# A change to a kernel

A Trainium2 kernel in Tile. Each change is traced through the code before it is run; then its result is given, and at the end why.

## The inputs

From the reference program:

~~~python
D_MODEL = 1024
BATCH = 1
SEQ = 1024
DEPTH = 1
MLA_HEADS = 8
QK_NOPE_DIM = 64
QK_ROPE_DIM = 32
QK_HEAD_DIM = QK_NOPE_DIM + QK_ROPE_DIM
V_HEAD_DIM = 64
Q_LORA_RANK = 384
KV_LORA_RANK = 256
ROPE_THETA = 10000.0
Q_BLOCK = 128
RWKV_HEADS = 8
RWKV_HEAD_DIM = 64
RWKV_DIM = RWKV_HEADS * RWKV_HEAD_DIM
DECAY_LORA = 64
AAA_LORA = 64
GATE_LORA = 128
GN_EPS = RWKV_HEAD_DIM * 1e-5
MLA_COLS = Q_LORA_RANK + KV_LORA_RANK + QK_ROPE_DIM
RWKV_COLS = 3 * RWKV_DIM + DECAY_LORA + AAA_LORA + GATE_LORA
GATE_COLS = 2 * D_MODEL
IN_COLS = MLA_COLS + RWKV_COLS + GATE_COLS
D_FF = 4 * D_MODEL
PLE_DIM = 256
RMS_EPS = 1e-6
kernel_name = "hybrid_mla_rwkv7_gated_block"
_first_inputs = setup_inputs
_narrow_inputs = setup_inputs
~~~

The reference program's inputs, by name, type and shape:

~~~text
x: float32 [1, 1024, 1024]
p: float32 [1, 1, 1024, 256]
positions: int32 [1, 1024]
g_mix: float32 [1, 1024]
w_in: float32 [1, 1024, 4512]
g_q_a: float32 [1, 384]
w_uq: float32 [1, 384, 768]
g_kv_a: float32 [1, 256]
w_ukv: float32 [1, 256, 1024]
w_o_mla: float32 [1, 512, 1024]
mu_rwkv: float32 [1, 1792]
w0: float32 [1, 512]
w2: float32 [1, 64, 512]
a0: float32 [1, 512]
a2: float32 [1, 64, 512]
g2: float32 [1, 128, 512]
k_k: float32 [1, 512]
k_a: float32 [1, 512]
r_k: float32 [1, 8, 64]
ln_x_w: float32 [1, 512]
ln_x_b: float32 [1, 512]
w_o_rwkv: float32 [1, 512, 1024]
w_out: float32 [1, 1024, 1024]
g_ffn: float32 [1, 1024]
w_ffn_up: float32 [1, 1024, 4096]
w_ffn_down: float32 [1, 4096, 1024]
g_ple: float32 [1, 1024]
w_ple_gate: float32 [1, 1024, 1024]
w_ple_proj: float32 [1, 256, 1024]
g_final: float32 [1024]
~~~

## The kernel

This version passes the check below. Parts that the changes do not touch are left out, as marked.

~~~python
import math
from contextlib import ExitStack
import numpy as np
import concourse.bass as bass
import concourse.tile as tile
from concourse import mybir
from concourse.masks import make_identity
from concourse._compat import with_exitstack
F32 = mybir.dt.float32
F32R = mybir.dt.float32r
BF16 = mybir.dt.bfloat16
I32 = mybir.dt.int32
AF = mybir.ActivationFunctionType
ALU = mybir.AluOpType
AX = mybir.AxisListType
PSUM = bass.MemoryType.PSUM
DRAM = bass.MemoryType.DRAM
P = 128
D = 1024
S = 1024
NB = D // P
H = 8
NOPE = 64
ROPE = 32
QKD = NOPE + ROPE
VD = 64
QR = 384
KVR = 256
RD = 512
MLA_COLS = QR + KVR + ROPE
RWKV_COLS = 3 * RD + 256
G0 = MLA_COLS + RWKV_COLS
DFF = 4096
PLE = 256
RMS_EPS = 1e-6
GN_EPS = 64 * 1e-5
EXPH = math.exp(-0.5)
CH = 64
NCH = S // CH
GT = 128
NG = S // GT
MAGIC = 1.5 * 2.0**23
NEG = -1e30
WR = 3
T_EARLY = 210
T_LATE = 600
T_MAIN = 308
T_PROJ = 4
EV = 3
ORDER = (0, 1, 2, 3)
V0 = 1
T_REST = 40
RV0 = 2
DEBUG = {}
def rope_columns():
    f = (np.float32(10000.0) ** (-np.arange(16, dtype=np.float32) / np.float32(16))).astype(np.float32)
    p = np.arange(P)
    cos = p < 96
    sign = np.where(cos | (p % 32 >= 16), 1.0, -1.0)
    return np.stack([f[p % 16], sign, np.where(cos, math.pi / 2, 0.0)], 1).astype(np.float32)
@with_exitstack
def tile_block(
    ctx, tc, x, p, positions, g_mix, w_in, g_q_a, w_uq, g_kv_a, w_ukv, w_o_mla,
    mu_rwkv, w0, w2, a0, a2, g2, k_k, k_a, r_k, ln_x_w, ln_x_b, w_o_rwkv,
    w_out, g_ffn, w_ffn_up, w_ffn_down, g_ple, w_ple_gate, w_ple_proj, g_final, freq, out,
):
    nc = tc.nc
    V, A, T, G = nc.vector, nc.scalar, nc.tensor, nc.gpsimd
    names = iter(range(10**7))
    x, out = x[0], out[0]
    p = p[0, 0]
    w_in, w_uq, w_ukv, w_o_mla = w_in[0], w_uq[0], w_ukv[0], w_o_mla[0]
    w2, a2, g2, w_o_rwkv, w_out = w2[0], a2[0], g2[0], w_o_rwkv[0], w_out[0]
    w_up, w_down, w_pg, w_pp = w_ffn_up[0], w_ffn_down[0], w_ple_gate[0], w_ple_proj[0]
    cp = ctx.enter_context(tc.tile_pool(name="const", bufs=1))
    wp = ctx.enter_context(tc.tile_pool(name="wts", bufs=2))
    psq = {}
    LOH = (slice(0, 64), slice(64, 128))
    dp = ctx.enter_context(tc.tile_pool(name="scratch", bufs=1, space=DRAM))
    def nm(s):
        return f"{s}_{next(names)}"
    def pool(stack, name, space=None):
        kw = {} if space is None else {"space": space}
        return stack.enter_context(tc.tile_pool(name=name, bufs=1, reuse_waits="tile", **kw))
    def psd(shape=(P, 2, 512), s="psd"):
        return psq["p"].tile(list(shape), F32, tag="psd", bufs=psq["nd"], name=nm(s))
    def psa(shape=(P, 512), s="psa"):
        return psq["p"].tile(list(shape), F32, tag="psa", bufs=2, name=nm(s))
    def pss(shape=(P, 2, 512), s="pss"):
        return psq["p"].tile(list(shape), F32, tag="pss", bufs=2, name=nm(s))
    def scratch(shape, s):
        return dp.tile(list(shape), F32, tag=s, name=s)
    def dbg(name, ap):
        if name in DEBUG:
            nc.sync.dma_start(DEBUG[name], ap)
    p0 = ctx.enter_context(ExitStack())
    psq["p"], psq["nd"] = pool(p0, "ps0", PSUM), 3
    def load_w(W, r0, kb, c0, cw):
        raw = wp.tile([P, kb, cw], F32, tag="wr", bufs=WR, name=nm("wr"))
        nc.sync.dma_start(raw, W[r0:r0 + kb * P, c0:c0 + cw].rearrange("(k q) c -> q k c", q=P))
        return raw
    col = {}
    def load_params(rows, q, name):
        n = sum(e[2] for e in rows)
        prow = cp.tile([n, P], F32, name=f"prow_{name}")
        pc = cp.tile([P, n], F32, name=f"pc_{name}")
        at = 0
        for key, ap, k in rows:
            if key == "r_k":
                ap = ap.rearrange("(j h) n -> j (h n)", h=2)
            else:
                ap = ap.rearrange("(j q) -> j q", q=P)
            q.dma_start(prow[at:at + k], ap)
            col[key] = (pc, at)
            at += k
        return prow, pc, n
    def param_columns(prow, pc, n):
        ps = psa(s="pps")
        T.transpose(out=ps[:, :n], in_=prow, identity=ident[:n, :n])
        V.tensor_copy(pc, ps[:, :n])
    def pcol(name, j=0, n=1):
        pc, at = col[name]
        return pc[:, at + j:at + j + n]
    xst = ctx.enter_context(ExitStack())
    xp = pool(xst, "xslots")
    def xslot(i, dt=F32R, s="xs"):
        return xp.tile([P, S], dt, tag=f"x{i}", name=nm(s))
    s0 = ctx.enter_context(ExitStack())
    tp = pool(s0, "st0")
    def ta(s="ta"):
        return tp.tile([P, S], F32, tag="ta", bufs=13, name=nm(s))
    xts, kraw = [], []
    for tb in range(NB):
        xts.append(ta("xt"))
        nc.sync.dma_start(xts[tb], x[tb * P:(tb + 1) * P, :])
        if tb in (1, 3):
            kraw.append(load_w(w_in, 0, NB, MLA_COLS + RD + len(kraw) * P, P))
    ident = cp.tile([P, P], F32, name="ident")
    make_identity(nc, ident)
    param_columns(*load_params([("g_mix", g_mix[0], 8)], nc.scalar, "mix"))
    warm = cp.tile([P, 1], F32, name="warm")
    V.memset(warm, 1.0)
    A.activation(warm, warm, AF.Sqrt)
    identb = cp.tile([P, P], BF16, name="identb")
    make_identity(nc, identb)
    cmask = cp.tile([P, P], BF16, name="cmask")
    G.memset(cmask, 0.0)
    G.affine_select(out=cmask, in_=cmask, pattern=[[-1, P]], compare_op=ALU.is_ge, fill=NEG, base=0, channel_multiplier=1)
    m_incl = cp.tile([P, CH], F32, name="m_incl")
    m_strict = cp.tile([P, CH], F32, name="m_strict")
# ... lines 151 to 155 left out
    scanm = cp.tile([P, 8 * CH], F32, name="scanm")
    V.memset(scanm, 1.0)
    V.memset(scanm.rearrange("p (c t) -> p c t", t=CH)[:, :, 0:1], 0.0)
    blk = cp.tile([P, P], F32, name="blk")
# ... lines 160 to 162 left out
    ones = cp.tile([P, P], F32, name="ones")
# ... lines 164 to 167 left out
    def rms_rstd(pool, ss, n, eps, w):
        v = pool.tile([P, w], F32, name=nm("rv"), tag=f"rv{w}")
        s = pool.tile([P, w], F32, name=nm("rs"), tag=f"rs{w}")
        r = pool.tile([P, w], F32, name=nm("rr"), tag=f"rr{w}")
        V.tensor_scalar(v, ss, 1.0 / n, eps, ALU.mult, ALU.add)
        A.activation(s, v, AF.Sqrt)
        V.reciprocal(r, s)
        V.tensor_tensor(s, r, r, ALU.mult)
        V.tensor_tensor(s, s, v, ALU.mult)
        V.tensor_scalar(s, s, -0.5, 1.5, ALU.mult, ALU.add)
        V.tensor_tensor(r, r, s, ALU.mult)
        return r
    def split_w(views, kb, m):
        wh = wp.tile([P, kb, m], F32R, tag="wh", bufs=2, name=nm("wh"))
        wl = wp.tile([P, kb, m], F32R, tag="wl", bufs=2, name=nm("wl"))
        for dst, src in views:
            A.copy(dst(wh), src)
            V.tensor_tensor(dst(wl), src, dst(wh).bitcast(F32), ALU.subtract)
        return wh, wl
    def mm_steps(acc, wh, wl, kb, rh, rl):
        for wt, rr in ((wh, (rh, rl)), (wl, (rh,))):
            for k in range(kb):
                for ri, r in enumerate(rr):
                    for h in range(2):
                        T.matmul(acc[:, h, :], lhsT=wt[:, k, :], rhs=r[k][:, h * 512:h * 512 + 512],
                                 start=wt is wh and k == 0 and ri == 0, stop=wt is wl and k == kb - 1)
                yield 0.43 * len(rr)
    def mm_cols(acc, wh, wl, kb, rh, rl, sl):
        for wt, rr in ((wh, (rh, rl)), (wl, (rh,))):
            for k in range(kb):
                for ri, r in enumerate(rr):
                    T.matmul(acc, lhsT=wt[:, k, :], rhs=r[k][:, sl], start=wt is wh and k == 0 and ri == 0, stop=wt is wl and k == kb - 1)
    def flat(t):
        return t.rearrange("q h c -> q (h c)")
    def dense(W, r0, kb, c0, ncols, rh, rl, evac, chunk=128, m0=0, hold=0, mid=None):
        held = []
        for c in range(c0, c0 + ncols, chunk):
            cw = min(chunk, c0 + ncols - c)
            raw = load_w(W, r0, kb, c, cw)
            for m in range(0, cw, P):
                wh, wl = split_w([(lambda t: t, raw[:, :, m:m + P])], kb, P)
                acc = psd()
                yield from mm_steps(acc, wh, wl, kb, rh, rl)
                held.append((m0 + (c - c0 + m) // P, acc))
                if len(held) == hold:
                    mid()
                if len(held) >= hold:
                    hold = 0
                    for e in held:
                        evac(*e)
                    held = []
    def run(g):
        for _ in g:
            pass
    def chainit(*gens):
        for g in gens:
            yield from g
    def lazy(f):
        yield from f()
    def weave(streams, lead=False):
        live = [[g, t, 0.0] for g, t in streams]
        head = live[0]
        while live:
            s = min(live, key=lambda e: e[2] / e[1])
            try:
                c = next(s[0])
            except StopIteration:
                live.remove(s)
                if lead and s is head:
                    return
                continue
            s[2] += c
            yield c
    def col_stats(pool, sq, dst_ps, c):
        for tb in range(NB):
            T.matmul(dst_ps[:, tb * c[1] + c[0]:tb * c[1] + c[0] + 1], lhsT=sq[:, tb * P:(tb + 1) * P], rhs=ones[:, 0:1], start=True, stop=True)
    def bcast_tokens(pool, r, dst, i):
        ps = psa(s="rT")
        T.transpose(out=ps[:NB, :P], in_=r, identity=ident)
        t = pool.tile([NB, P], F32, tag="rT", bufs=1, name=nm("rT"))
        V.tensor_copy(t, ps[:NB, :P])
        nc.sync.dma_start(row_d[i].rearrange("o (b q) -> (o b) q", q=P), t)
        nc.sync.dma_start(dst, row_d[i].broadcast_to([P, S]))
    def sumsq_rstd(pool, tot, n, dst, i):
        st = psa(s="st")
        col_stats(pool, tot, st, (0, 1))
        bcast_tokens(pool, rms_rstd(pool, st[:, :NB], n, RMS_EPS, NB), dst, i)
    def add_square(tt, acc, i, b):
        if i == 0:
            acc[0] = tt("ssq")
            A.activation(acc[0], b, AF.Square)
        else:
            t = tt("sq")
            A.activation(t, b, AF.Square)
            V.tensor_tensor(acc[0], acc[0], t, ALU.add)
    def split_act(src, hi, lo, scale=None):
        if scale is None:
            A.copy(hi, src)
            V.tensor_tensor(lo, src, hi.bitcast(F32), ALU.subtract)
        else:
            A.activation(hi, src, AF.Copy, scale=scale)
            V.scalar_tensor_tensor(lo, src, scale, hi.bitcast(F32), ALU.mult, ALU.subtract)
    rkv_d = scratch([3, RD, S], "rkv_d")
    sa_d = scratch([2, RD, S], "sa_d")
    cum_d = scratch([RD, S], "cum_d")
    ah_d = scratch([NG, P, 8 * CH], "ah_d")
    bh_d = scratch([NG, P, 8 * CH], "bh_d")
    row_d = scratch([4, 1, S], "row_d")
    lat_d = scratch([5, P, S], "lat_d")
    kpr_d = scratch([64, S], "kpr_d")
    g_d = scratch([RD, S], "g_d")
    gate_d = scratch([2 * D, S], "gate_d")
    yb_d = scratch([2, RD, S], "yb_d")
    l_d = scratch([NCH, 4, 4, 32, CH], "l_d")
    xt_d = scratch([2, P, 1024], "xt_d")
    kh_d = scratch([RD, S], "kh_d")
    def fm(d, g):
        return d.rearrange("(j q) t -> q j t", q=P)[:, :, g * GT:(g + 1) * GT]
    def c8(t):
        return t.rearrange("q j (c t) -> q (j c) t", t=CH)
    def f2(t):
        return t.rearrange("q j t -> q (j t)")
    xh = [xslot(2 * i, F32R, "xh") for i in range(NB)]
    xl = [xslot(2 * i + 1, F32R, "xl") for i in range(NB)]
    with s0:
        ss = cp.tile([P, NB], F32, name="ssx")
        omu = cp.tile([P, 14], F32, name="omu")
        kws = [split_w([(lambda t: t, raw)], NB, P) for raw in kraw]
        kacc = [psd(s="k") for _ in range(2)]
        for q in range(4):
            two = range(2 * q, 2 * q + 2)
            for tb in two:
                junk = tp.tile([P, S], F32, tag="junk", bufs=2, name=nm("junk"))
# ... lines 301 to 308 left out
            for f in range(0, NB, 2):
# ... lines 310 to 313 left out
                for i in range(2):
                    split_act(pt[:, i * 256:i * 256 + 256], xh[f + i][:, sl], xl[f + i][:, sl], pcol("g_mix", f + i))
            for u in range(2):
                mm_cols(flat(kacc[u])[:, sl], *kws[u], NB, xh, xl, sl)
        param_columns(*rest)
        V.tensor_scalar(omu, pcol("mu", 0, 14), -1.0, 1.0, ALU.mult, ALU.add)
        def shift(m, acc, dst):
            A.activation(dst, flat(acc), AF.Copy, scale=omu[:, m:m + 1])
            V.scalar_tensor_tensor(dst[:, 1:], flat(acc)[:, :-1], pcol("mu", m), dst[:, 1:], ALU.mult, ALU.add)
        selc = tp.tile([P, 4, H], F32, name="selc")
# ... lines 324 to 326 left out
        selr = tp.tile([P, 4, H], F32R, name="selr")
# ... lines 328 to 330 left out
        selt = tp.tile([64, 4, P], F32R, name="selt")
        A.copy(selt.rearrange("q j t -> q (j t)"), zero[:, :4 * P])
        rns = tp.tile([64, S], F32R, name="rns")
# ... lines 334 to 341 left out
        def pair(s):
            return [tp.tile([P, S], F32R, tag="lohi", bufs=4, name=nm(s)) for _ in range(2)]
        def evac_k(j, acc):
            z = kz[j] = ta("kz")
            shift(4 + j, acc, z)
            nc.sync.dma_start(rkv_d[1, j * P:(j + 1) * P, :], z)
            sq = ta("ksq")
            A.activation(sq, z, AF.Square, scale=pcol("k_k", j))
            hi, lw = pair("ksq")
            split_act(sq, hi, lw)
            for h in range(2):
                hs = slice(h * 512, h * 512 + 512)
                for i, t in enumerate((hi, lw)):
                    T.matmul(nps[h][:H], lhsT=selr[:, j, :], rhs=t[:, hs], start=j == 0 and i == 0, stop=j == 3 and i == 1)
# ... lines 356 to 358 left out
        def evac_lo(m, acc):
            z = ta("zs")
            shift(12 + m, acc, z)
            if m == 0:
                A.activation(z[0:64], z[0:64], AF.Tanh)
                for n, (r, o) in enumerate((LOH, LOH[::-1])):
                    t = tp.tile([P, S], F32R, name=f"lora{n}")
# ... lines 366 to 368 left out
            else:
                A.activation(z, z, AF.Sigmoid)
                lora_in[2] = pair("lo")
                split_act(z, *lora_in[2])
        run(dense(w_in, 0, NB, MLA_COLS + 3 * RD, 256, xh, xl, evac_lo))
        run(dense(w_in, 0, NB, MLA_COLS + RD + 2 * P, 2 * P, xh, xl, evac_k, m0=2))
        lraw = tp.tile([P, 3, RD], F32, name="lraw")
        for h in range(2):
# ... lines 377 to 379 left out
        lw_h = tp.tile([P, 3, RD], F32R, name="lw_h")
        lw_l = tp.tile([P, 3, RD], F32R, name="lw_l")
# ... lines 382 to 412 left out
        V.tensor_tensor(rns[32:32 + H], rn, rns[0:H].bitcast(F32), ALU.subtract)
        def evac_rv(m, acc):
            w, j = (0, m) if m < 4 else (2, m - 4)
            z = src["z"]()
            shift(4 * w + j, acc, z)
            nc.sync.dma_start(rkv_d[w, j * P:(j + 1) * P, :], z)
        src = {"z": lambda: ta("zs")}
        run(dense(w_in, 0, NB, MLA_COLS, RV0 * P, xh, xl, evac_rv))
        for j in range(4):
            acc = psd(s="nb")
            for h in range(2):
                T.matmul(acc[:, h, :], lhsT=selt[0:32 + H, j, :], rhs=rns[0:32 + H, h * 512:h * 512 + 512], start=True, stop=True)
            V.scalar_tensor_tensor(kz[j], kz[j], pcol("k_k", j), flat(acc), ALU.mult, ALU.mult)
            nc.sync.dma_start(kh_d[j * P:(j + 1) * P, :], kz[j])
    p0.close()
    with ExitStack() as wk:
        psq["p"], psq["nd"] = pool(wk, "psA", PSUM), 2
        psx = psq["p"]
        mp = pool(wk, "cols")
        def t4(s="t4"):
            return mp.tile([P, S], F32, tag="t4", bufs=2, name=nm(s))
        src["gt"] = lambda: t4("gt")
        src["z"] = lambda: t4("zs")
        def evac_gate(m, acc):
            t = src["gt"]()
            A.copy(t, flat(acc))
            nc.sync.dma_start(gate_d[m * P:(m + 1) * P, :], t)
        cq, sqt = {}, {}
        def te(s):
            return src["early"].tile([P, S], F32, tag="te", bufs=6, name=nm(s))
        def evac_c(m, acc):
            cq[m] = te("cq")
            A.copy(cq[m], flat(acc))
            w = m >= 3
            if m in (0, 3):
                sqt[w] = te("ssq")
                A.activation(sqt[w], cq[m], AF.Square)
            else:
                sq = t4("sq")
                A.activation(sq, cq[m], AF.Square)
                V.tensor_tensor(sqt[w], sqt[w], sq, ALU.add)
        def norm_latent(ms, n, g, i):
            rb = te("rb")
            sumsq_rstd(src["early"], sqt[ms[0] >= 3], n, rb, i)
            for i, m in enumerate(ms):
                V.scalar_tensor_tensor(cq[m], cq[m], pcol(g, i), rb, ALU.mult, ALU.mult)
                nc.sync.dma_start(lat_d[m], cq[m])
            yield 1
        def kpe_raw():
            raw = load_w(w_in, 0, NB, QR + KVR, ROPE)
            wh, wl = split_w([(lambda t, i=i: t[:, :, i * 32:i * 32 + 32], raw) for i in range(3)]
                             + [(lambda t: t[:, :, 96:112], raw[:, :, 16:32]), (lambda t: t[:, :, 112:128], raw[:, :, 0:16])], NB, P)
            acc = psd(s="kpe")
            yield from mm_steps(acc, wh, wl, NB, xh, xl)
            t = te("kpr")
            A.copy(t[64:128], flat(acc)[64:128])
            nc.sync.dma_start(kpr_d, t[64:128])
        def until(g, cost):
            done = 0.0
            while done < cost:
                c = next(g, None)
                if c is None:
                    return
                done += c
                yield c
        def latent_cols():
            q = dense(w_in, 0, NB, 0, QR, xh, xl, evac_c)
            yield from dense(w_in, 0, NB, QR, KVR, xh, xl, evac_c, m0=3)
            yield from until(q, 12)
            yield from norm_latent((3, 4), KVR, "g_kv", 0)
            yield from q
            yield from kpe_raw()
            yield from norm_latent((0, 1, 2), QR, "g_q", 1)
        main = chainit(
            latent_cols(),
            dense(w_in, 0, NB, MLA_COLS + RV0 * P, RD - RV0 * P, xh, xl, evac_rv, m0=RV0),
            dense(w_in, 0, NB, MLA_COLS + 2 * RD, RD, xh, xl, evac_rv, m0=4),
            dense(w_in, 0, NB, G0, 2 * D, xh, xl, evac_gate))
        bp = pool(wk, "wkv")
        state, grp = {}, {}
        def t2k(s, dt=F32):
            return bp.tile([P, 4, GT], dt, tag="t2k", bufs=9, name=nm(s))
        def cbc(name):
            return pcol(name, 0, 4).unsqueeze(2).to_broadcast([P, 4, GT])
        blkr = bp.tile([P, 4, P], F32, name="blkr")
        for j in range(4):
            V.tensor_scalar(blkr[:, j, :], blk, pcol("r_k", j), None, ALU.mult)
        mts = [bp.tile([P, 32, CH], F32, name=f"mt{b}") for b in range(2)]
        for mt in mts:
            for h in range(2):
                G.memset(mt[h * 64 + 32:h * 64 + 64, :, 0:32], 0.0)
        with ExitStack() as rg:
            ep = src["early"] = pool(rg, "early")
            def early(g):
                sw, k, a, e1, e2, ah = (t2k(n) for n in ("sw", "k", "a", "e1", "e2", "ah"))
                for t, d in ((sw, sa_d[0]), (k, kh_d), (a, sa_d[1])):
                    nc.sync.dma_start(t, fm(d, g))
                V.tensor_tensor_scan(f2(sw), scanm, f2(sw), 0.0, ALU.mult, ALU.add)
                nc.sync.dma_start(fm(cum_d, g), sw)
                A.activation(e1, sw, AF.Exp, scale=-EXPH)
                A.activation(e2, sw, AF.Exp, scale=EXPH)
                V.scalar_tensor_tensor(c8(ah)[:, :, 1:], c8(k)[:, :, 1:], -1.0, c8(e1)[:, :, :-1], ALU.mult, ALU.mult)
                V.tensor_scalar(c8(ah)[:, :, 0:1], c8(k)[:, :, 0:1], -1.0, None, ALU.mult)
                nc.sync.dma_start(ah_d[g], f2(ah))
                V.tensor_tensor(a, a, k, ALU.mult)
                V.tensor_tensor(a, a, e2, ALU.mult)
                nc.sync.dma_start(bh_d[g], f2(a))
                yield 2
                for c in range(2):
                    ps = psa((P, 4, CH), s="L")
                    for j in range(4):
                        for h in range(2):
                            R = LOH[h]
                            T.matmul(ps[R, j, :], lhsT=c8(a)[R, 2 * j + c, :], rhs=c8(ah)[R, 2 * j + c, :], start=True, stop=True)
                    lt = ep.tile([P, 4, CH], F32, tag="lt", bufs=3, name=nm("lt"))
                    A.copy(lt, ps)
                    nc.sync.dma_start(l_d[2 * g + c].rearrange("j u s t -> (u s) j t"), lt)
                yield 1.5
            def inverse(b):
                U = ep.tile([P, 32, 32], F32, tag="U", bufs=1, name=nm("U"))
                for u in range(4):
                    nc.sync.dma_start(U[u * 32:(u + 1) * 32],
                                      l_d[b * 8:(b + 1) * 8, :, u].rearrange("c j s t -> (c j) s t")[:, :, (u % 2) * 32:(u % 2) * 32 + 32])
                X = ep.tile([P, 32, 32], F32, tag="X", bufs=1, name=nm("X"))
                Xf = X.rearrange("q a b -> q (a b)")
                V.memset(Xf, 0.0)
                V.memset(Xf[:, 0:1024:33], 1.0)
                pr = ep.tile([P, 1024], F32, tag="prd", bufs=1, name=nm("prd"))
                for t in range(1, 32):
                    pv = pr[:, :t * t].rearrange("q (a b) -> q a b", b=t)
                    V.tensor_tensor(pv, X[:, 0:t, 0:t], U[:, 0:t, t].unsqueeze(1).to_broadcast([P, t, t]), ALU.mult)
                    V.tensor_reduce(X[:, 0:t, t], pv, AX.X, ALU.add)
                    if t % 4 == 0:
                        yield t * 0.25
                nc.sync.dma_start(xt_d[b], Xf)
                mt = mts[b]
                for u in range(4):
                    k = u % 2
                    nc.sync.dma_start(mt[u * 32:u * 32 + 32, :, k * 32:k * 32 + 32],
                                      xt_d[b, u * 32:(u + 1) * 32].rearrange("c (a t) -> a c t", a=32))
                x0 = ep.tile([P, 32, 32], F32, tag="x0", bufs=1, name=nm("x0"))
                lr = ep.tile([P, 32, 32], F32, tag="lr", bufs=1, name=nm("lr"))
                for h in range(2):
                    nc.sync.dma_start(lr[h * 64:h * 64 + 32], l_d[b * 8:(b + 1) * 8, :, 2 * h].rearrange("c j s t -> s (c j) t")[:, :, 32:64])
                xc = ep.tile([P, 32, 32], F32, tag="prd", bufs=1, name=nm("xc"))
                for h in range(2):
                    Rt = slice(h * 64, h * 64 + 32)
                    A.copy(xc[Rt], mt[Rt, :, 0:32])
                    V.transpose(x0[Rt].rearrange("q a b -> q (a b)"), xc[Rt].rearrange("q a b -> q (a b)"))
                yield 3
                for c in range(8):
                    y2 = psa((P, 4, CH), s="y2")
                    for j in range(4):
                        for h in range(2):
                            Rt, Rb = slice(h * 64, h * 64 + 32), slice(h * 64 + 32, h * 64 + 64)
                            T.matmul(y2[Rb, j, 0:32], lhsT=lr[Rt, c * 4 + j, :], rhs=x0[Rt, c * 4 + j, :], start=True, stop=True)
                    ys = ep.tile([P, 4, 32], F32, tag="y2s", bufs=2, name=nm("y2s"))
                    for h in range(2):
                        Rb = slice(h * 64 + 32, h * 64 + 64)
                        A.copy(ys[Rb], y2[Rb, :, 0:32])
                    for j in range(4):
                        for h in range(2):
                            Rt, Rb = slice(h * 64, h * 64 + 32), slice(h * 64 + 32, h * 64 + 64)
                            T.matmul(y2[Rt, j, 32:64], lhsT=ys[Rb, j, :], rhs=mt[Rb, c * 4 + j, 32:64], start=True, stop=True)
                    for h in range(2):
                        Rt = slice(h * 64, h * 64 + 32)
                        A.copy(mt[Rt, c * 4:c * 4 + 4, 32:64], y2[Rt, :, 32:64])
                    yield 1
            first = chainit(*(early(g) for g in range(4)))
            second = chainit(weave([(inverse(0), 40), (chainit(*(early(g) for g in range(4, 8))), 22)]), inverse(1))
            run(weave([(chainit(first, second), T_EARLY), (main, T_MAIN)], lead=True))
        with ExitStack() as rg:
            kp = pool(rg, "late")
            def pre(g):
                cum, k, a, r, v = (t2k(n) for n in ("cum", "k", "a", "r", "v"))
                q3 = kp.tile([P, 3, 8, CH], F32, tag="q3", bufs=3, name=nm("q3"))
                sh = kp.tile([P, 8, 2, CH], F32, tag="sh", bufs=1, name=nm("sh"))
                nc.sync.dma_start(cum, fm(cum_d, g))
                nc.sync.dma_start(a, fm(sa_d[1], g))
                nc.sync.dma_start(k, fm(rkv_d[1], g))
                nc.sync.dma_start(r, fm(rkv_d[0], g))
                for h in range(2):
                    R = LOH[h]
                    nc.sync.dma_start(q3[R, h].rearrange("q a t -> q (a t)"), ah_d[g, R])
                    nc.sync.dma_start(sh[R, :, h], bh_d[g, R].rearrange("q (a t) -> q a t", t=CH))
                nc.sync.dma_start(v, fm(rkv_d[2], g))
                e1 = t2k("e1")
                A.activation(e1, cum, AF.Exp, scale=-EXPH)
                A.activation(cum, cum, AF.Exp, scale=EXPH)
                e2 = cum
                V.scalar_tensor_tensor(a, a, -1.0, cbc("k_a"), ALU.add, ALU.mult)
                V.scalar_tensor_tensor(a, a, 1.0, k, ALU.add, ALU.mult)
                for h in range(2):
                    R = LOH[h]
                    V.tensor_tensor(sh[R, :, 1 - h], c8(a)[R], c8(e2)[R], ALU.mult)
                yield 2
                V.tensor_tensor(q3[:, 2], c8(r), c8(e1), ALU.mult)
                V.tensor_tensor(r, r, a, ALU.mult)
                bo = psa((P, 4, GT), s="bo")
                for j in range(4):
                    T.matmul(bo[:, j, :], lhsT=blkr[:, j, :], rhs=r[:, j, :], start=True, stop=True)
                bv = kp.tile([P, 4, GT], F32, tag="bv", bufs=3, name=nm("bv"))
                V.tensor_tensor(bv, v, bo, ALU.mult)
                st = kp.tile([P, 8, 2, CH], F32, tag="st", bufs=2, name=nm("st"))
                dc = kp.tile([P, 8], F32, tag="dc", bufs=3, name=nm("dc"))
                A.copy(dc, c8(e1)[:, :, CH - 1])
                V.tensor_tensor(st.rearrange("q a b t -> q a (b t)"), sh.rearrange("q a b t -> q a (b t)"),
                                dc.unsqueeze(2).to_broadcast([P, 8, 2 * CH]), ALU.mult)
                grp[g] = dict(q3=q3, st=st, dc=dc, bv=bv)
                yield 2
                for c in range(2):
                    ar = kp.tile([P, 8, CH], F32, tag="ar", bufs=4, name=nm("ar"))
                    for h in range(2):
                        R, O = LOH[h], LOH[1 - h]
                        ps = psa((P, 4, P), s="sc")
                        for j in range(4):
                            T.matmul(ps[:, j, :], lhsT=sh[R, 2 * j + c].rearrange("q b t -> q (b t)"),
                                     rhs=q3[R, h:3:2 - h, 2 * j + c, :], start=True, stop=True)
                        V.tensor_tensor(ar[:, h * 4:h * 4 + 4], ps[:, :, CH:], m_incl.unsqueeze(1).to_broadcast([P, 4, CH]), ALU.mult)
                        V.tensor_tensor(q3[O, h, c:8:2, :], ps[O, :, 0:CH], m_strict[O].unsqueeze(1).to_broadcast([64, 4, CH]), ALU.mult)
                    grp[g][c] = ar
                    yield 2
            def new_w():
                return kp.tile([P, 2, 4, CH], F32, tag="W", bufs=2, name=nm("W"))
            def chain(ci):
                g, c = divmod(ci, 2)
                G_ = grp[g]
                q3, st, dc, ar = G_["q3"], G_["st"], G_["dc"], G_[c]
                mt, mc = mts[ci // 8], (ci % 8) * 4
                if c == 0:
                    v = kp.tile([P, 4, GT], F32, tag="v2", bufs=1, name=nm("v2"))
                    nc.sync.dma_start(v, fm(rkv_d[2], g))
                    state["v"] = v
                    state["yc"] = kp.tile([P, 2, 4, CH], F32, tag="yc", bufs=2, name=nm("yc"))
                    state["ys"] = kp.tile([P, 8], F32, tag="ysum", bufs=2, name=nm("ys"))
                v, W = state["v"], state["W"]
                pv = psa((P, 4, CH), s="vT")
                for j in range(4):
                    for h in range(2):
                        R, O = LOH[h], LOH[1 - h]
                        T.matmul(pv[O, j, :], lhsT=v[R, j, c * CH:(c + 1) * CH], rhs=ident[R, R], start=True, stop=True)
                for h in range(2):
                    O = LOH[1 - h]
                    A.copy(W[O, h], pv[O])
                pb = psa((P, 4, P), s="bk")
                for j in range(4):
                    T.transpose(out=pb[:, j, :], in_=st[:, 2 * j + c].rearrange("q b t -> q (b t)"), identity=ident)
                bk = kp.tile([P, 4, P], F32, tag="bk", bufs=2, name=nm("bk"))
                A.copy(bk, pb)
                dt = kp.tile([P, 4, CH], F32, tag="dt", bufs=1, name=nm("dt"))
                for h in range(2):
                    R = LOH[h]
                    G.tensor_tensor(dt[R], W[R, h], dc[R, c:8:2].unsqueeze(2).to_broadcast([64, 4, CH]), ALU.mult)
                pc_ = psx.tile([P, 2, 4, CH], F32, tag="pc", bufs=1, name=nm("pc"))
                py = psx.tile([P, 4, CH], F32, tag="py", bufs=1, name=nm("py"))
                for j in range(4):
                    for h in range(2):
                        T.matmul(pc_[LOH[h], 0, j, :], lhsT=q3[:, h, 2 * j + c, :], rhs=W[:, h, j, :], start=True, stop=True)
                qs = kp.tile([P, 4, CH], F32, tag="qs", bufs=1, name=nm("qs"))
                V.tensor_copy(qs, pc_[:, 0])
                for j in range(4):
                    for h in range(2):
                        R = LOH[h]
                        T.matmul(py[R, j, :], lhsT=q3[R, 2, 2 * j + c, :], rhs=W[R, h, j, :], start=j == 0, stop=False)
                yield 2
                for j in range(4):
                    for h in range(2):
                        R = LOH[h]
                        T.matmul(pc_[R, 1, j, :], lhsT=mt[R, mc + j, :], rhs=qs[R, j, :], start=True, stop=True)
                V.tensor_copy(W[LOH[0], 0], pc_[LOH[0], 1])
                A.copy(W[LOH[1], 1], pc_[LOH[1], 1])
                yield 1
                for j in range(4):
                    for h in range(2):
                        T.matmul(pc_[LOH[h], 0, j, :], lhsT=bk[:, j, h * 64:h * 64 + 64], rhs=W[:, h, j, :], start=True, stop=True)
                Wn = new_w()
                for h in range(2):
                    R = LOH[h]
                    V.tensor_tensor(Wn[R, h], pc_[R, 0], dt[R], ALU.add)
                state["W"] = Wn
                for j in range(4):
                    for h in range(2):
                        T.matmul(py[LOH[h], j, :], lhsT=ar[:, h * 4 + j, :], rhs=W[:, h, j, :], start=False, stop=j == 3)
                yield 2
                yc, ys = state["yc"], state["ys"]
                mean = kp.tile([P, 4], F32, tag="mean", bufs=2, name=nm("mean"))
                V.tensor_reduce(mean, py, AX.X, ALU.add)
                V.tensor_scalar(mean, mean, 1.0 / CH, None, ALU.mult)
                V.tensor_tensor(yc[:, c], py, mean.unsqueeze(2).to_broadcast([P, 4, CH]), ALU.subtract)
                sq = kp.tile([P, 4, CH], F32, tag="ysq", bufs=1, name=nm("ysq"))
                A.activation(sq, yc[:, c], AF.Square)
                V.tensor_reduce(ys[:, c * 4:c * 4 + 4], sq, AX.X, ALU.add)
                yield 1
                if c == 1:
                    state["tail"] = finish(g, yc, ys)
            def finish(g, yc, ys):
                r = rms_rstd(kp, ys, CH, GN_EPS, 8)
                ycf = yc.rearrange("q a j t -> q (a j) t")
                V.tensor_tensor(ycf, ycf, r.unsqueeze(2).to_broadcast([P, 8, CH]), ALU.mult)
                yield 0.5
                pt = psa((P, 4, 2, CH), s="yT")
                for j in range(4):
                    for cc in range(2):
                        for h in range(2):
                            R = LOH[h]
                            T.matmul(pt[R, j, cc, :], lhsT=yc[R, cc, j, :], rhs=ident[R, R], start=True, stop=True)
                yn = kp.tile([P, 4, GT], F32, tag="yn", bufs=1, name=nm("yn"))
                for j in range(4):
                    A.activation(yn[:, j], pt[:, j].rearrange("q c t -> q (c t)"), AF.Identity, bias=pcol("ln_b", j), scale=pcol("ln_w", j))
                V.tensor_tensor(yn, yn, grp[g]["bv"], ALU.add)
                gt = t2k("g")
                nc.sync.dma_start(gt, fm(g_d, g))
                V.tensor_tensor(yn, yn, gt, ALU.mult)
                hi, lw = (t2k(n, F32R) for n in ("yh", "yl"))
                split_act(yn, hi, lw)
                nc.sync.dma_start(fm(yb_d[0], g), hi.bitcast(F32))
                nc.sync.dma_start(fm(yb_d[1], g), lw.bitcast(F32))
                yield 1
            def recurrence():
                W = new_w()
                for h in range(2):
                    V.memset(W[LOH[h], h], 0.0)
                state["W"] = W
                yield from pre(0)
                for g in range(NG):
                    tail = state.pop("tail", None)
                    parts = [chain(2 * g)] + ([tail] if tail else []) + [chain(2 * g + 1)]
                    streams = [(chainit(*parts), 13)]
                    if g + 1 < NG:
                        streams.append((pre(g + 1), 8))
                    yield from weave(streams)
            run(weave([(recurrence(), T_LATE), (main, T_MAIN)], lead=True))
            tail = state["tail"]
            next(tail)
            run(until(main, 10))
            run(tail)
    with ExitStack() as rg:
        sp = pool(rg, "att")
        scale = QKD**-0.5
        N, R, X = slice(0, 64), slice(64, 96), slice(96, 128)
        def slot(i, dt=F32, s="slot"):
            return sp.tile([P, S], dt, tag=f"s{i}", name=nm(s))
        lat = [(slot(2 * m, F32R, "chi"), slot(2 * m + 1, F32R, "clo")) for m in range(5)]
        tab = slot(21, F32, "tab")
        kpe = []
        def rope_tables():
            freq_sb = cp.tile([P, 3], F32, name="freq_sb")
            nc.sync.dma_start(freq_sb, freq)
            posi, kf = slot(16, F32, "posi"), slot(17, F32, "kf")
            ang = tab
            nc.sync.dma_start(posi.bitcast(I32), positions.broadcast_to([P, S]))
            V.tensor_copy(ang, posi.bitcast(I32))
            V.tensor_scalar(ang, ang, freq_sb[:, 0:1], None, ALU.mult)
            V.tensor_scalar(kf, ang, 1.0 / (2 * math.pi), MAGIC, ALU.mult, ALU.add)
            V.tensor_scalar(kf, kf, -MAGIC, None, ALU.add)
            c1 = 6.28125
            c2 = float((np.array([2 * math.pi - c1], np.float32).view(np.uint32) & np.uint32(0xFFFFF000)).view(np.float32)[0])
            for c in (c1, c2, 2 * math.pi - c1 - c2):
                V.scalar_tensor_tensor(ang, kf, -c, ang, ALU.mult, ALU.add)
            V.tensor_scalar(ang, ang, freq_sb[:, 2:3], None, ALU.add)
            for cmp_, lim in ((ALU.is_gt, math.pi), (ALU.is_lt, -math.pi)):
                V.tensor_scalar(kf, ang, lim, -2 * lim, cmp_, ALU.mult)
                V.tensor_tensor(ang, ang, kf, ALU.add)
            V.tensor_scalar(ang, ang, 3.1415925, -3.1415925, ALU.min, ALU.max)
            A.activation(ang, ang, AF.Sin)
            V.tensor_scalar(ang, ang, freq_sb[:, 1:2], None, ALU.mult)
            yield 3
            t, kpr = slot(12, F32, "kpt"), slot(16, F32, "kpr")
            nc.sync.dma_start(kpr[64:128], kpr_d)
            V.tensor_tensor(t[R], kpr[X], tab[X], ALU.mult)
            V.tensor_tensor(kpr[R], kpr[R], tab[R], ALU.mult)
            V.tensor_tensor(kpr[R], kpr[R], t[R], ALU.add)
            kpe.append(kpr)
            yield 1
        cnt = [0]
        def gate_tmp():
            cnt[0] += 1
            return slot((10, 11)[cnt[0] % 2], F32, "gt")
        src["gt"] = gate_tmp
        with ExitStack() as pst:
            psq["p"], psq["nd"] = pool(pst, "psB", PSUM), 2
            pv = psq["p"]
            def psv(s="v"):
                return pv.tile([P, 512], F32, tag="pv", bufs=2, name=nm(s))
            def psa_v():
                return psa(s="v")
            def latents():
                for n, m in enumerate((3, 4, 0, 1, 2)):
                    t = slot((12, 13)[n % 2], F32, "latf")
                    nc.sync.dma_start(t, lat_d[m])
                    split_act(t, *lat[m])
                    yield 2
            ch, cl = [lat[3][0], lat[4][0]], [lat[3][1], lat[4][1]]
            vt = [slot(22 + i, F32, "vt").rearrange("q (b c) -> q b c", b=2) for i in range(4)]
            wv = []
            def value_weights():
                views = []
                for k in range(2):
                    raw = load_w(w_ukv, k * P, 1, 0, H * 128).rearrange("q o (h c) -> q (o h) c", c=128)
                    views.append((lambda t, k=k: t[:, k, :].rearrange("q (h c) -> q h c", c=64), raw[:, :, 64:128]))
                wv.extend([slot(14, F32R, "wvh").rearrange("q (k c) -> q k c", k=2), slot(15, F32R, "wvl").rearrange("q (k c) -> q k c", k=2)])
                for dst, v in views:
                    split_act(v, dst(wv[0]), dst(wv[1]))
                yield 1
            def values(b0, b1, ps):
                for tb in range(b0, b1):
                    acc = ps()
                    n = 0
                    for k in range(2):
                        for a, b in ((ch, wv[0]), (cl, wv[0]), (ch, wv[1])):
                            T.matmul(acc, lhsT=a[k][:, tb * P:(tb + 1) * P], rhs=b[:, k, :], start=n == 0, stop=n == 5)
                            n += 1
                    A.copy(vt[tb // 2][:, tb % 2, :], acc)
                    yield 1.3
            qh, ql = [lat[m][0] for m in range(3)], [lat[m][1] for m in range(3)]
            qt, uq = {}, {}
            def keys(h, ps):
                rv = load_w(w_ukv, 0, 2, h * P, 256).rearrange("q k (h c) -> q k h c", c=128)
                wh, wl = split_w([(lambda t, i=i: t[:, :, i * 64:i * 64 + 64], rv[:, :, i, 0:64]) for i in range(2)], 2, P)
                for b in range(2):
                    bs = slice(b * 512, b * 512 + 512)
                    acc = ps("kn")
                    mm_cols(acc, wh, wl, 2, ch, cl, bs)
                    for i in range(2):
                        k = kt[(h + i) % 4]
                        split_act(acc[i * 64:i * 64 + 64], k[0][N, bs], k[1][N, bs])
                    yield 1.3
            def queries(h, ps):
                if h % 2 == 0:
                    raw = wp.tile([P, 3, 2 * QKD], F32, tag="wr", bufs=WR, name=nm("uq"))
# ... lines 843 to 848 left out
                for b in range(2):
# ... lines 850 to 853 left out
                    t1 = sp.tile([P, 512], F32, tag="t1", bufs=1, name=nm("t1"))
                    t2 = sp.tile([P, 512], F32, tag="t2", bufs=1, name=nm("t2"))
# ... lines 856 to 861 left out
                qt[h] = q
            prep = chainit(latents(), lazy(rope_tables), value_weights(), values(0, V0, psa_v), queries(0, psv))
            run(weave([(main, T_REST), (prep, 20)]))
            kt = [(xslot(8 + 2 * i, F32R, "kh"), xslot(9 + 2 * i, F32R, "kl")) for i in range(4)]
            split_act(kpe[0][R], kt[0][0][R], kt[0][1][R])
            A.copy(kt[1][0][R], kt[0][0][R])
            V.tensor_copy(kt[1][1][R], kt[0][1][R])
            run(keys(0, psv))
            run(values(V0, NB, psa_v))
            for i in range(2, 4):
                for a in range(2):
                    G.dma_start(kt[i][a][R], kt[0][a][R])
        pa = pool(rg, "psC", PSUM)
        pa.tile([P, 2, 512], F32, tag="pss", bufs=2, name="pss_first")
        def ps1(tag, bufs, s):
            return pa.tile([P, 512], F32, tag=tag, bufs=bufs, name=nm(s))
        def project(h):
            if h % 2 == 0:
                yield from keys(h, lambda s: ps1("pj", 1, s))
            yield from queries(h, lambda s: ps1("pj", 1, s))
        oh, ol = {}, {}
        def front(h, q2):
            (qh_, ql_), (kh_, kl_) = qt[h], kt[h % 4]
            prs = []
            for i in range(2):
# ... lines 887 to 892 left out
                sc = pa.tile([P, 2, 512], F32, tag="pss", bufs=2, name=nm("s"))
# ... lines 894 to 901 left out
                nmx = sp.tile([P, 1], F32, tag="nmx", bufs=4, name=nm("nmx"))
# ... lines 903 to 905 left out
                rs = sp.tile([P, 1], F32, tag="rs", bufs=4, name=nm("rs"))
                A.activation(pr_t[:, :n].rearrange("q (a b) -> q a b", a=pieces), sc[:, :pieces, :w], AF.Exp, bias=nmx, accum_out=rs)
                ri = sp.tile([P, 1], F32, tag="ri", bufs=4, name=nm("ri"))
# ... lines 909 to 913 left out
        def back(h, q2, prs):
# ... lines 915 to 918 left out
            for i in range(2):
                qb = 2 * q2 + i
                pT = slot(12 + i, F32, "probT")
                for g in range((qb + 4) // 4):
# ... lines 923 to 926 left out
                    state["ev"] += 1
                    if state["ev"] % EV:
                        A.copy(pT[:, g * 512:g * 512 + nb * P], tp_[:, :nb * P])
                    else:
# ... lines 931 to 945 left out
        def attend(h):
            for q2 in ORDER:
                prev = state["back"]
                yield from front(h, q2)
                if prev:
                    yield from back(*prev)
        state = {"pr": 0, "ev": 0, "back": None}
        for h in range(H):
            streams = [(attend(h), 12.0)]
            if h + 1 < H:
                streams.append((project(h + 1), T_PROJ))
            run(weave(streams))
        run(back(*state["back"]))
    with ExitStack() as rg:
        psd_stack = rg.enter_context(ExitStack())
        psq["p"], psq["nd"] = pool(psd_stack, "psD", PSUM), 3
        rp = pool(rg, "res")
        def t4(s="t4"):
            return rp.tile([P, S], F32, tag="t4", bufs=3, name=nm(s))
        def aslot(i, dt=F32R, s="as"):
            return rp.tile([P, S], dt, tag=f"a{i}", name=nm(s))
        def gate(m, acc, dst):
            t = t4("gate")
            nc.sync.dma_start(t, gate_d[m * P:(m + 1) * P, :])
            A.activation(t, t, AF.Sigmoid)
            V.tensor_tensor(dst, flat(acc), t, ALU.mult)
# ... lines 972 to 975 left out
        res = [rp.tile([P, S], F32, name=f"res{i}") for i in range(NB)]
        run(dense(w_o_rwkv, 0, 4, 0, D, bh, bl, lambda m, acc: gate(8 + m, acc, res[m]), chunk=256))
        mh, ml = {}, {}
        def evac_a(m, acc):
            t = t4("mix")
            gate(m, acc, t)
            V.tensor_tensor(t, t, res[m], ALU.add)
            mh[m], ml[m] = aslot(2 * m, F32R, "mh"), aslot(2 * m + 1, F32R, "ml")
            split_act(t, mh[m], ml[m])
        run(dense(w_o_mla, 0, 4, 0, D, oh, ol, evac_a, chunk=256))
        for h in range(2):
            xts = []
# ... lines 988 to 997 left out
        def evac_out(m, acc):
            V.tensor_tensor(res[m], flat(acc), res[m], ALU.add)
            fh[m], fl[m] = xslot(2 * m, F32R, "fh"), xslot(2 * m + 1, F32R, "fl")
            split_act(res[m], fh[m], fl[m], pcol("g_ffn", m))
            add_square(t4, ssq, m, res[m])
        def evac_res(m, acc):
            V.tensor_tensor(res[m], flat(acc), res[m], ALU.add)
        def evac_last(m, acc):
            evac_res(m, acc)
            gh[m], gl[m] = xslot(2 * m, F32R, "gh"), xslot(2 * m + 1, F32R, "gl")
            split_act(res[m], gh[m], gl[m], pcol("g_ple", m))
            add_square(t4, ssq2, m, res[m])
        run(dense(w_out, 0, NB, 0, D, mh, ml, evac_out))
        rb = aslot(14, F32, "rb")
        ph, pl = [aslot(10 + i, F32R, "ph") for i in range(2)], [aslot(12 + i, F32R, "pl") for i in range(2)]
        hix = [0]
        for q in range(8):
# ... lines 1015 to 1019 left out
            def evac_up(m, acc, hh=hh, hl=hl):
                t = t4("up")
                V.scalar_tensor_tensor(t, flat(acc), 0.0, rb, ALU.max, ALU.mult)
                A.activation(t, t, AF.Square)
                split_act(t, hh[m], hl[m])
            run(dense(w_up, 0, NB, q * 512, 512, [fh[i] for i in range(NB)], [fl[i] for i in range(NB)], evac_up,
                      hold=0 if q else 2, mid=lambda: sumsq_rstd(rp, ssq[0], D, rb, 2)))
            run(dense(w_down, q * 512, 4, 0, D, hh, hl, evac_last if q == 7 else evac_res, chunk=256))
            if q == 0:
                pins = []
                for h in range(2):
                    pin = wp.tile([P, 4, PLE], F32, tag="wr", bufs=WR, name=nm("pin"))
# ... lines 1032 to 1042 left out
        def evac_proj(m, acc):
            prj[m] = aslot(m, F32, "prj")
            A.copy(prj[m], flat(acc))
        run(dense(w_pp, 0, 2, 0, D, ph, pl, evac_proj, chunk=512))
        tot = aslot(14, F32, "tot")
        def evac_ple(m, acc, sl=slice(0, S)):
# ... lines 1049 to 1061 left out
        FULL = 5
        run(dense(w_pg, 0, NB, 0, FULL * P, gh, gl, lambda m, acc: evac_ple(m, flat(acc)), hold=2,
                  mid=lambda: sumsq_rstd(rp, ssq2[0], D, rb2, 3)))
        wts = {}
# ... lines 1066 to 1070 left out
        def half_unit(m, h):
            acc = psq["p"].tile([P, 512], F32, tag="pb", bufs=6, name=nm("pb"))
            sl = slice(h * 512, h * 512 + 512)
            mm_cols(acc, *wts[m], NB, gh, gl, sl)
            evac_ple(m, acc, sl)
        def half_stats(h):
            st = psa(s="stf")
            for i in range(4):
                tb = h * 4 + i
                T.matmul(st[:, i:i + 1], lhsT=tot[:, tb * P:(tb + 1) * P], rhs=ones[:, 0:1], start=True, stop=True)
            rstd[h] = rms_rstd(rp, st[:, :4], D, RMS_EPS, 4)
        def finish(tb):
            o = aslot(tb % 5, F32, "o")
            r = rstd[tb // 4][:, tb % 4:tb % 4 + 1]
            for g in range(2):
                acc = psq["p"].tile([P, 512], F32, tag="pb", bufs=6, name=nm("fin"))
                for i in range(4):
                    T.transpose(out=acc[:, i * P:(i + 1) * P], in_=res[g * 4 + i][:, tb * P:(tb + 1) * P], identity=ident)
                if g:
                    A.activation(o[:, 512:], acc, AF.Copy, scale=r)
                else:
                    V.tensor_scalar(o[:, :512], acc, r, None, ALU.mult)
            nc.sync.dma_start(out[tb * P:(tb + 1) * P, :], o)
# ... lines 1094 to 1108 left out
_INS = ["x", "p", "positions", "g_mix", "w_in", "g_q_a", "w_uq", "g_kv_a", "w_ukv", "w_o_mla", "mu_rwkv", "w0", "w2",
        "a0", "a2", "g2", "k_k", "k_a", "r_k", "ln_x_w", "ln_x_b", "w_o_rwkv", "w_out", "g_ffn", "w_ffn_up",
        "w_ffn_down", "g_ple", "w_ple_gate", "w_ple_proj", "g_final"]
_OUTS = [((1, 1024, 1024), "float32")]
def kernel(**inputs):
# ... lines 1114 to 1120 left out
    for name in _INS:
        a = _np.ascontiguousarray(inputs[name])
        arrays[f"in_{name}_dram"] = a
        args.append(nc.dram_tensor(f"in_{name}_dram", a.shape, _mybir.dt.from_np(a.dtype), kind="ExternalInput").ap())
    fr = rope_columns()
    arrays["in_freq_dram"] = fr
    args.append(nc.dram_tensor("in_freq_dram", fr.shape, _mybir.dt.from_np(fr.dtype), kind="ExternalInput").ap())
    for i, (shape, dtype) in enumerate(_OUTS):
        dt = _mybir.dt.from_np(_np.dtype(dtype))
        args.append(nc.dram_tensor(f"out_{i}_dram", shape, dt, kind="ExternalOutput").ap())
    with _tile.TileContext(nc) as tc:
# ... lines 1132 to 1136 left out
~~~

## The check

Each version is built for the chip and then run in the instruction-level simulator with its race detector on. The run must end, and the outputs must be finite and agree with the reference within bounds. A version can fail by a data race, a semaphore race, a deadlock, NaN or inf, wrong values, a read of memory that it has not written, or a refusal by the build. The simulator fills memory that was never written with NaN and refuses most reads of bytes that still belong to an earlier tile. Tile gives a tile its slot at its first write; tiles of one tag take their slots in the order in which the code first writes them, while other ready work may be reordered; a deadlock over slots is found when the kernel is built. The race detector takes semaphore waits and drains, with what follows from them, as order. Queue order serves between TensorE's matmuls and transposes, except in the row-tile case below; on another engine it does not order a compute instruction's write after an earlier compute instruction's read, whatever the distance. It also counts as data races, when nothing orders them, two engines on one PSUM bank and 32-partition quadrant, reads included; two matmuls from different row tiles of one tiling mode into one bank and quadrant; and two Pool instructions in which different Q7 cores both read or both write the same 16 partitions, the cores being counted from each operand's start partition. A wait on an engine's compute instruction covers its earlier compute instructions. Most reads of SBUF or PSUM bytes last written under another tensor's name are refused, padding included.

## Change 1, to the kernel above

~~~diff
--- before.py
+++ after.py
@@ -42,7 +42,7 @@
 MAGIC = 1.5 * 2.0**23
 NEG = -1e30
 WR = 3
-T_EARLY = 210
+T_EARLY = 260
 T_LATE = 600
 T_MAIN = 308
 T_PROJ = 4
~~~

### Trace

1. The diff has one hunk: `T_EARLY = 210` becomes `T_EARLY = 260`. The constant appears once in the printed code, in `run(weave([(chainit(first, second), T_EARLY), (main, T_MAIN)], lead=True))`. No shape, tag, bank or index changes. What changes is the order in which the code writes the early stream and `main`, and how far `main` has come when the early stream ends.

2. Weave rule. `s = min(live, key=lambda e: e[2] / e[1])` picks the stream with the smallest cost over weight, the first on a tie. `if lead and s is head: return` stops the weave as soon as the head is picked and found exhausted. `main` stays paused at its last yield.

3. Cost of the head. `early` yields 2 and then 1.5; the second yield stands outside `for c in range(2)`, so each group costs 3.5 and eight cost 28. `inverse` yields `t * 0.25` for t = 4, 8, ..., 28, which is 112 * 0.25 = 28, then 3, then 1 for each of 8 trips: 39. Two inverses cost 78. The inner weave has no `lead` and passes every cost through. The head totals 106.

4. Cost of `main`. `mm_steps` with kb = 8 yields 8 * 0.86 + 8 * 0.43 = 10.32 per 128-column tile. `latent_cols` has 2 KV tiles, 3 Q tiles, one `kpe_raw` tile and two `yield 1`: 61.92 + 2 = 63.92. `until` only splits the Q stream. The rest of r is `RD - RV0 * P` = 256 columns, 2 tiles, ending at 84.56. v is 512 columns, 4 tiles, ending at 125.84. The gates follow.

5. Where `main` stands when the head ends. With 210 the weave returns once `main` has reached 106 * 308 / 210 = 155.5, well inside the gates. With 260 the threshold is 106 * 308 / 260 = 125.57.

6. Does `latent_cols` still end inside the pool `early`, from which `te` draws? It ends at 63.92, and the next trips into r and v resume past its last yield, all before the weave returns. The `te` tiles are safe. The r columns, finished at 84.56, are likewise evacuated in time.

7. Is v finished? The last v tile starts at 115.52. Its eight `wh` steps reach 122.40; the `wl` steps go 122.83, 123.26, ..., 124.98, 125.41, 125.84. At 125.41 the keys are 0.40718 for `main` and 106/260 = 0.40769 for the head, so `main` is picked again and yields at 125.84, key 0.40857. Now the head is smaller, raises StopIteration, and the weave returns. The gaps are far above float rounding.

8. What has not been written at that point? In `dense`, `yield from mm_steps(...)` precedes `held.append(...)` and `evac(*e)`. The yield at 125.84 is the last inside `mm_steps`, so `evac_rv(7, acc)` needs one more `next`. Its line `nc.sync.dma_start(rkv_d[w, j * P:(j + 1) * P, :], z)` with w = 2, j = 3 has not been traced: rows 384 to 511 of `rkv_d[2]` hold nothing.

9. Who is resumed first in the late weave? Both counters start at 0.0 and the tie goes to `recurrence()`. It calls `pre(0)`, which runs to its first `yield 2` and on the way issues `nc.sync.dma_start(v, fm(rkv_d[2], g))`. `fm` takes all four j blocks of tokens 0 to 127, so block j = 3 is read before its writer is traced. Only then is `main` resumed, and the store comes as a write after that read. Tile's dependences follow traced order, so it cannot put the store first. The store and read are therefore not a race, but the read gets never-written DRAM.

10. Does a later line replace these bytes? In `pre(0)`, `V.tensor_tensor(bv, v, bo, ALU.mult)` uses this `v`. The reload `v2` in `chain` serves only `pv`. `bv` enters `V.tensor_tensor(yn, yn, grp[g]["bv"], ALU.add)` in `finish`, then `yb_d` and the output. The NaN fill in j = 3 therefore survives.

11. The paused accumulator: the pending `acc` is a `psd` tile of `psA`, whose stack `wk` stays open across both weaves, so its later evacuation is legal.

12. Weighing: the early read is fixed by trace-time arithmetic and occurs on every schedule. `rkv_d` is partly written and has its own tag, so no earlier tile owns the bytes; the NaN fill is loaded and goes through `bv`. The cause is a read of unwritten scratch, and the expected symptom is NaN on the way, with refusal of the read itself the second possibility.

Verdict before the run: it produces NaN or inf (chance of passing: 4 in 100).

### Result

The version produced NaN or inf.

~~~text
NonfiniteError: rkv_d_148 has 16384 nan elements, 25%
~~~

## Trying a fix

Steps 7 to 9 found this. `rkv_d_148` with 16384 nan elements is the unstored 128 rows times 128 tokens, a quarter (25%) of one `fm` view's 65536. The `T_EARLY` line set it off; `evac_rv(7, acc)` must be traced before `pre(0)` reads.

~~~diff
--- before.py
+++ after.py
@@ -582,4 +582,5 @@
             second = chainit(weave([(inverse(0), 40), (chainit(*(early(g) for g in range(4, 8))), 22)]), inverse(1))
             run(weave([(chainit(first, second), T_EARLY), (main, T_MAIN)], lead=True))
+            run(until(main, 2))
         with ExitStack() as rg:
             kp = pool(rg, "late")
~~~

The first resumption of `main` traces the missing store, then starts a gate tile; three steps of 0.86 end at 128.42. `T_EARLY` stays 260, and `pre(0)` now reads after the store. The new tiles come from `psA`, `cols` and `wts`, all open. More gate work than before the change is left for `T_REST`, beside `queries`, whose slots are partly left out; since the failing version already built with that backlog, a slot deadlock is unlikely. Chance of passing: 91 in 100.

The patched version passed the check.

The run confirms that tracing the store before `pre(0)` cures the fault; the patched version was not run on a chip. `T_EARLY` stays 260. What it gives up is three gate steps, now written ahead of `pre(0)` instead of woven with the late stream. The 2 is tied to these weights: at 280 the threshold would be 116.6, and it would fall short; draining r and v would hold for any weight.

## Why change 1 failed

The rule is that a dependence follows the order in which the code writes the accesses: a scratch read traced before a store does not wait for that store and gets the old bytes. It comes from Tile's tracking of accesses in traced order. Before the change the threshold of 155.5 lay well beyond 125.84, so `main` was already in the gates and all of v had been stored.

A chip would be harmed as well: the order is fixed in the program, so `v` would load whatever DRAM held there, finite or not, and `bv` would carry it to the output.

The trace in hindsight. The verdict was right. Steps 7 and 8 decided it, and both hold: the pause at 125.84 falls after the last matmul step but before `evac`. The message settles the doubt left in step 12: the NaN is reported in the DRAM tile that is read, not as a refused read or later in `bv`. Step 9 holds too: the patched version passed once the store was traced ahead of the read.

To carry over. When a weight or a yielded cost in a `lead=True` weave changes, compute where the other generator is paused at the return, and check that every store after its last yield has been traced before the next phase reads that scratch.
